# A change to a kernel

A Trainium2 kernel in raw Bass. Each change is traced through the code before it is run; then its result is given, and at the end why.

## The inputs

From the reference program:

~~~python
D_MODEL = 1024
BATCH = 1
SEQ = 512
DEPTH = 2
CHUNK = 64
N_META = 16
EPS = 1e-6
GLA_HEADS = 4
GLA_DV = D_MODEL // 2 // GLA_HEADS
GLA_DK = GLA_DV // 2
GLA_LOWRANK = 16
GLA_TAU = 16.0
FOX_DH = 64
FOX_HEADS = D_MODEL // 2 // FOX_DH
Q_BLOCK = 128
FORGET_BIAS_INIT = 4.0
D_FF = 128 * (-(-8 * D_MODEL // (3 * 128)))
CONV_W = 3
GLA_WIDTH = GLA_HEADS * GLA_DV
FOX_WIDTH = FOX_HEADS * FOX_DH
MIX_WIDTH = GLA_WIDTH + FOX_WIDTH
IN_SIZES = (GLA_HEADS * GLA_DK, GLA_HEADS * GLA_DK, GLA_WIDTH, GLA_WIDTH, GLA_LOWRANK,
            FOX_WIDTH, FOX_WIDTH, FOX_WIDTH, FOX_HEADS)
N_IN = sum(IN_SIZES)
DEPTH_2 = 1
N_HEADS = 8
HEAD_DIM = 128
ATTN_WIDTH = N_HEADS * HEAD_DIM
N_IDX_HEADS = 8
IDX_DIM = 64
TOPK_MAX = 256
CONV_WIDTH = D_MODEL
CONV_K = 3
D_FF_2 = ((8 * D_MODEL // 3 + 255) // 256) * 256
IDX_SCALE = (N_IDX_HEADS ** -0.5) * (IDX_DIM ** -0.5)
PROJ_WIDTH = int(sum(_PROJ_SIZES))
PROJ_SPLITS = [int(s) for s in np.cumsum(_PROJ_SIZES)[:-1]]
def setup_inputs(seed=0):
    out = dict(first_inputs(seed))
    for name, value in second_inputs(seed + 1).items():
        if name != "x":
            out[name + "_2"] = value
    return out
def setup_inputs(seed=0):
    import zlib
    import numpy as np
    out = dict(_drawn_inputs(seed))
    spreads = {}
    factors = {'gla_norm': 3.904, 'norm_mix_g_2': 2.725, 'norm_ffn_g_2': 11.273, 'norm_final_g_2': 8.027}
    for name, (base, spread) in spreads.items():
        noise = np.random.default_rng([zlib.crc32(name.encode()), seed]).standard_normal(out[name].shape)
        drawn = base * np.exp(spread * noise) if base else spread * noise
        out[name] = __import__('jax').numpy.asarray(drawn.astype(out[name].dtype))
    for name, factor in factors.items():
        out[name] = (out[name] * factor).astype(out[name].dtype)
    return out
~~~

## The kernel

This version passes the check below. Parts that the changes do not touch are left out, as marked.

~~~python
from collections import deque
from contextlib import ExitStack
from itertools import zip_longest
import numpy as np
import concourse.bass as bass
from concourse import mybir
F32 = mybir.dt.float32
F32R = mybir.dt.float32r
BF16 = mybir.dt.bfloat16
ALU = mybir.AluOpType
ACT = mybir.ActivationFunctionType
AX = mybir.AxisListType
D = 1024
L = 528
NM = 16
# ... lines 16 to 18 left out
NFF = DFF // 128
TOK = [(0, 16), (16, 128), (144, 128), (272, 128), (400, 128)]
# ... lines 21 to 53 left out
def tiles():
# ... lines 55 to 58 left out
        step = 1024 // cols
# ... lines 60 to 128 left out
    cols, at = [], 0
# ... lines 130 to 150 left out
PLAN = tiles()
ROLE = [role for _, role in PLAN]
SIZE = [nk * sum(n for _, n in cols) for (_, _, _, nk, cols), _ in PLAN]
WIDE = [sum(n for _, n in cols) for (_, _, _, _, cols), _ in PLAN]
AT = {role: i for i, role in enumerate(ROLE)}
TOKEN_MAJOR = ("gk", "gv", "fv", "vv")
# ... lines 157 to 164 left out
def places():
    place, was, early, n, first, run = {}, {}, {}, 0, 0, 0
    last, k = [-1] * (NW * WMAX), 0
    for i, role in enumerate(ROLE):
# ... lines 169 to 183 left out
        before = max(last[at:at + size])
# ... lines 185 to 190 left out
def raw_places():
    at, lay, read, ring, count, n, freed = {}, {}, {}, {}, {}, 0, -1
    last = [-1] * RAW
    for i, role in enumerate(ROLE):
# ... lines 195 to 197 left out
        at[i], ring[i], count[i] = n, i % LOADS, i // LOADS + 1
# ... lines 199 to 205 left out
def weight_places():
    entries, at, made, of_run, ready, size, sums, run = [], {}, [], [], {}, 0, 0, -1
    for i, (entry, role) in enumerate(PLAN):
# ... lines 209 to 239 left out
PLACE, WAS, EARLY = places()
RAWAT, RAWLAY, RAWREAD, RING, LOADED = raw_places()
# ... lines 242 to 252 stand in the diff
    return -(-len(fox_tiles(u)) // 4)
def fox_round(l, u, r):
    return sum(fox_rounds(v) for v in range(u)) + r + l * sum(fox_rounds(v) for v in range(12))
def schedule():
# ... lines 257 to 259 left out
    done = set()
    def step(*what):
        steps.append(what)
# ... lines 263 to 372 left out
    def run(fg, bg=(), rate=lambda: 1.0):
        due, back, alive = 0.0, iter(bg), True
        for _ in fg:
# ... lines 376 to 385 left out
        for _ in back:
# ... lines 387 to 389 left out
    def seven():
# ... lines 391 to 393 left out
        while ROLE[state["next"]][0] == "seven":
            i = state["next"]
            _, f, half, jj, p = ROLE[i]
# ... lines 397 to 458 left out
    def operands(f):
# ... lines 460 to 462 left out
        return [dict(enumerate((("norm7", f, j) for j in range(8)), 2)),
# ... lines 464 to 486 left out
    def attention(l):
# ... lines 488 to 491 left out
        def fg():
# ... lines 493 to 504 left out
                yield from fm(hook=("rms", ("attn", l)), at=6, before={7: ("ffsel", l)}, hold=True)
                held.insert(1, first)
                let_go()
# ... lines 508 to 515 stand in the diff
                    yield
                while role[0] == "gr" and "out" not in done:
                    yield
# ... lines 519 to 530 left out
            for _ in range(5):
# ... lines 532 to 547 left out
        def last_query():
            if ("mix", 4) in done and ("out of", ("fq", l, 3)) in done:
                for what in late:
                    step(*what)
                late.clear()
        def bg():
# ... lines 554 to 577 left out
            while ("fv", l) not in done:
# ... lines 579 to 592 left out
            for u in range(13):
# ... lines 594 to 615 left out
                last_query()
                yield
                if kind == 0 and p:
                    step("nsum", l, p - 1, 0)
                yield
                last_query()
                yield
                if u == 12:
# ... lines 624 to 631 stand in the diff
            done.add(("mix", 7))
        done.difference_update([x for x in done if x in ("state", "out") or x[0] in ("pair", "mix")])
        run(fg(), bg(), lambda: RATE_FOX if "out" in done else RATE_OUT if "state" in done else RATE_STATE)
# ... lines 635 to 676 left out
    def index_and_conv():
        step("idxpads")
        state["spread"] = True
        def fg():
# ... lines 681 to 684 left out
            for _ in range(24):
# ... lines 686 to 691 left out
            for _ in range(16):
# ... lines 693 to 710 left out
    def heads():
        state["spread"] = True
        def fg():
# ... lines 714 to 720 left out
            for _ in range(8 - GATES, 8):
                yield from fm()
        def bg():
            for s in range(34):
# ... lines 725 to 728 left out
                if s < 32:
# ... lines 730 to 733 left out
                    step("ds", s)
# ... lines 735 to 737 left out
                if 2 <= s < 34:
                    step("do", s - 2)
# ... lines 740 to 744 left out
    def plain(n):
        def fg():
            for _ in range(n):
# ... lines 748 to 803 left out
    def mix():
        for _ in range(16):
# ... lines 806 to 851 left out
def banks():
    out, g = {}, 0
    for i, role in enumerate(ROLE):
# ... lines 855 to 873 left out
def tapped():
    out = {}
    for what in STEPS:
        if what[0] == "rest" and ROLE[what[1]][0] == "up" and what[2] == 0:
            _, l, half, jj, which = ROLE[what[1]]
# ... lines 879 to 908 left out
    def one(self):
        self.n += 1
        return self.sem, 1
class Signals:
    def __init__(self, nc, ctx):
        def new(name):
            return ctx.enter_context(nc.semaphore(name))
# ... lines 916 to 925 left out
        self.ft, self.fs = new("ft"), new("fs")
        self.fo, self.nsum = new("fo"), new("nsum")
        self.iw, self.iscore = new("iw"), new("iscore")
        self.dt, self.ds, self.do = new("dt"), new("ds"), new("do")
        self.w_hi, self.a_hi, self.square, self.rms = new("w_hi"), new("a_hi"), new("square"), new("rms")
        self.rms_ln, self.act = new("rms_ln"), new("act")
        self.square_half, self.rms_half, self.rms_pool = new("square_half"), new("rms_half"), new("rms_pool")
        self.tm_act, self.tm_shift, self.meta_in = new("tm_act"), new("tm_shift"), new("meta_in")
# ... lines 934 to 940 stand in the diff
        self.mid_sq, self.qi_hi, self.ki_hi, self.relu = new("mid_sq"), new("qi_hi"), new("ki_hi"), new("relu")
        self.z_hi, self.sig_b, self.conv2 = new("z_hi"), new("sig_b"), new("conv2")
        self.d_hi, self.d_exp, self.d_pt, self.attn = new("d_hi"), new("d_exp"), new("d_pt"), new("attn")
# ... lines 944 to 946 left out
        self.tm_meta = new("tm_meta")
        self.sums_dve, self.seven_in, self.seven_lo = new("sums_dve"), new("seven_in"), new("seven_lo")
        self.mid_sum = new("mid_sum")
        self.last, self.sq_half = new("last"), new("sq_half")
# ... lines 951 to 957 stand in the diff
        self.d_lo, self.d_max, self.d_last, self.d_norm = new("d_lo"), new("d_max"), new("d_last"), new("d_norm")
        self.mixed, self.m_lo, self.final = new("mixed"), new("m_lo"), new("final")
        self.final_pool, self.made = new("final_pool"), new("made")
        self.consts, self.pool, self.sel, self.meta_pool = new("consts"), new("pool"), new("sel"), new("meta_pool")
        self.kzero, self.idxzero, self.vzero = new("kzero"), new("idxzero"), new("vzero")
OWN, LYING = {1: 0, 2: 1, 5: 2, 6: 3}, {7: 0, 4: 1, 3: 2, 8: 3}
class Memory:
    def __init__(self, nc, ctx, nvec):
        def sb(name, shape, dt=F32, c=ctx):
            return c.enter_context(nc.sbuf_tensor(name, shape, dt))
# ... lines 968 to 981 left out
        self.ident = sb("ident", [128, 128])
# ... lines 983 to 985 left out
        self.after = sb("after", [128, 128])
        self.ones = sb("ones", [128, 128])
        self.ind2 = sb("ind2", [128, 2])
        self.both = sb("both", [128, 128])
# ... lines 990 to 996 left out
        self.X = ctx.enter_context(nc.psum_tensor("X", [128, 4, 512], F32))
        with ExitStack() as c:
# ... lines 999 to 1006 left out
            self.fv = sb("fv", [128, 5, 512], F32, c)
# ... lines 1008 to 1021 left out
            with ExitStack() as cf:
                self.negc = sb("negc", [128, 4, L], F32, cf)
# ... lines 1024 to 1026 left out
                    self.woL = sb("woL", [128, 6, 256], F32R, cw)
                self.Sb = sb("Sb", [128, 4, L], F32, cf)
                self.PT = sb("PT", [128, 12, 128], F32, cf)
# ... lines 1030 to 1035 stand in the diff
            self.scratch1 = [flat(t[:, 7:11, :]) for t in scratch]
            self.hidH = sb("hidH", [128, 11, L], F32R, c)
            self.real_high = flat(self.hidH[:, :, :])[:, 32:32 + 11 * 512].rearrange("p (k t) -> p k t", k=11)
# ... lines 1039 to 1047 left out
        with ExitStack() as c:
# ... lines 1049 to 1051 left out
            self.masks = [sb(f"mask{i}", [128, 4 + TOK[i + 1][0] + 128], F32, c) for i in range(4)]
# ... lines 1053 to 1111 left out
        elif p in LYING and f == 2:
            t = self.scratch[LYING[p] % 2][:, 1024 * (LYING[p] // 2):1024 * (LYING[p] // 2) + 1024]
        elif p in LYING:
# ... lines 1115 to 1131 left out
    def psum(self, i, rows=slice(0, 128)):
# ... lines 1133 to 1138 left out
TM_LAST = [i for i, role in enumerate(ROLE) if role[0] in TOKEN_MAJOR and (i + 1 == len(PLAN) or ROLE[i + 1][:-1] != role[:-1])]
TM_CHUNK = {i: n + 1 for n, i in enumerate(i for i, role in enumerate(ROLE) if role[0] in TOKEN_MAJOR)}
TM_NTH = {ROLE[i][:-1]: n + 1 for n, i in enumerate(TM_LAST)}
def pe_program(nc, m, s):
    e = nc.tensor
    X = m.X
# ... lines 1145 to 1175 left out
        elif role[0] in ("down", "d2"):
# ... lines 1177 to 1285 left out
    def tm(i, j):
# ... lines 1287 to 1291 left out
        if c == 0:
            if j == 0:
                if n > 1:
                    e.wait_ge(s.tm_meta, n - 1)
# ... lines 1296 to 1349 left out
        for bank, lo, n in FULL:
# ... lines 1351 to 1365 left out
    def rtok(key):
# ... lines 1367 to 1371 left out
        for j, (t0, _) in enumerate(TOK):
            done = e.matmul(X[:, 2, 2 * j:2 * j + 1], m.rbc[:, t0:t0 + 128], m.ident[:, 0:1], start=True, stop=True)
        done.then_inc(s.rtok_mm, 1)
    BLOCKS = ((0,), (1, 2), (3, 4))
    def gz(l):
# ... lines 1377 to 1379 left out
        e.wait_ge(s.kzero, l + 1)
        for bk, q in (0, 0), (1, 0), (2, 0), (1, 1), (2, 1):
            t0, g = TOK[BLOCKS[bk][q]][0], (96, 32, 64)[bk]
# ... lines 1383 to 1386 left out
    def gb(l, bk):
        e.wait_ge(s.la, 3 * l + bk + 1)
        mt = TOK[BLOCKS[bk][0]][1]
        for q, j in enumerate(BLOCKS[bk]):
# ... lines 1391 to 1401 left out
    def gst(l, c):
        if c == 0:
            e.wait_ge(s.tm_act, 2 * TM_NTH["gv", l])
            e.wait_ge(s.tm_dve, 2 * TM_NTH["gv", l])
            e.wait_ge(s.tm_meta, TM_NTH["gv", l])
# ... lines 1407 to 1409 left out
        for d in range(c, min(c + 2, 5)):
            for pr in range(2):
                for hh in range(2):
                    q = slice(64 * hh, 64 * hh + 64)
                    for hf in range(2 if d else 1):
                        r, at = slice(64 * hf, 64 * hf + 64) if d else slice(0, 16), 256 * (d % 2) + 128 * pr
# ... lines 1416 to 1419 left out
    def go(l, v):
# ... lines 1421 to 1425 left out
        for c in range(9):
            t0, nt = (0, 16) if c == 0 else (16 + 64 * (c - 1), 64)
            if lo <= t0 < lo + n:
                for hh in range(2):
                    q = slice(64 * hh, 64 * hh + 64)
# ... lines 1431 to 1434 left out
    def gn(l, v):
        n = HALVES[v % 2][1]
        if v == 0:
            e.wait_ge(s.gdec_exp, l + 1)
            e.wait_ge(s.tm_meta, TM_NTH["fv", l])
# ... lines 1440 to 1444 left out
    def fs(l, u):
        p, kind, n = u // 3, u % 3, 12 * l + u
# ... lines 1447 to 1453 left out
        if kind == 2:
            e.wait_ge(s.f_meta, 2 * (4 * l + p) + 2)
        pieces, diagonal = [], []
        for i, at in FOX[kind]:
            t0 = TOK[i][0]
# ... lines 1459 to 1463 left out
        if kind == 1:
            pieces.append((TOK[4][0], 0, NM, 400))
        for tq, lo, nk, at in pieces:
            for c, (a, k) in enumerate(((m.qH, m.kH), (m.qH, m.kL), (m.qL, m.kH))):
                for hh in range(2):
                    r = slice(64 * hh, 64 * hh + 64)
                    e.matmul(X[:, hh, at:at + nk], a[r, p % 2, tq:tq + 128], k[r, p % 2, lo:lo + nk], start=(c == at == 0),
                             stop=(c == 2 and at == 400), skip_group_check=True)
        for at, mt in diagonal:
# ... lines 1473 to 1477 left out
    def ft(l, u, r):
        tiles, t = fox_tiles(u)[4 * r:4 * r + 4], fox_round(l, u, r)
        e.wait_ge(s.f_norm, 2 * (12 * l + u) + tiles[-1][0] + 1)
        if (u, r) == (0, 0):
            e.wait_ge(s.gn_ln, 4 * l + 4)
        elif r == 0:
            e.wait_ge(s.f_pt, t)
        elif r == 1:
            if u:
                e.wait_ge(s.f_out, 12 * l + u)
            if u % 3 == 0 and u:
# ... lines 1489 to 1496 stand in the diff
        if u == 0:
# ... lines 1498 to 1503 stand in the diff
        if kind == 0 and p:
# ... lines 1505 to 1520 stand in the diff
            e.wait_ge(s.nsq, 4 * l + p + 1)
        else:
            e.wait_ge(s.n_ln, 2 * (4 * l + p) + 1)
            if p < 3:
                e.wait_ge(s.f_pt, fox_round(l, 3 * p + 3, 1) + 1)
        e.matmul(X[:, 3, 0:264], m.both[:, :], m.osq[:, 264 * q:264 * q + 264], start=True, stop=True).then_inc(s.nsum, 1)
    def iw():
        e.wait_ge(s.psum, NTH["evac", AT["ki",]])
        e.wait_ge(s.mid, 1)
        for i in range(4):
            t0 = TOK[i + 1][0]
            done = e.transpose(X[:, 2, 8 * i:8 * i + 8], m.tmpn[64:72, 2, t0:t0 + 128], m.ident[64:72, 64:72])
        done.then_inc(s.iw, 1)
    def iscore(i, h):
        end = TOK[i + 1][0] + 128
# ... lines 1536 to 1546 left out
        for pair in range(h // 2, (h + heads) // 2):
            for c, (a, k) in enumerate(((m.qiH, m.kiH), (m.qiH, m.kiL), (m.qiL, m.kiH))):
                for bank, lo, nn in parts:
                    for hh in range(2):
                        r = slice(64 * hh, 64 * hh + 64)
# ... lines 1552 to 1556 left out
    def dt(n):
# ... lines 1558 to 1561 left out
        for j in range(i + 2):
            o = X[:, 2, 128 * j:128 * j + 128] if j < 4 else X[:, 1, 0:128]
            done = e.transpose(o, m.Sb2[b][:, TOK[j][0]:TOK[j][0] + 128], m.ident[:, :])
        done.then_inc(s.dt, 1)
    def ds(n):
        h, i = divmod(n, 4)
        end, hb = TOK[i + 1][0] + 128, h % 2
# ... lines 1569 to 1575 left out
        for c, (a, k) in enumerate(((m.q2H, m.k2H), (m.q2H, m.k2L), (m.q2L, m.k2H))):
# ... lines 1577 to 1579 left out
        done.then_inc(s.ds, 1)
    def do(n):
        h, i = divmod(n, 4)
        if n == 0:
            e.wait_ge(s.tm_act, 2 * TM_NTH["vv", 1])
            e.wait_ge(s.tm_dve, 2 * TM_NTH["vv", 1])
            e.wait_ge(s.tm_meta, TM_NTH["vv", 1])
# ... lines 1587 to 1594 left out
        done.then_inc(s.do, 1)
    e.wait_ge(s.consts, 1)
    for _ in range(WARM):
        e.matmul(X[:, 3, 0:128], m.ident[:, :], m.ident[:, :], start=True, stop=True)
    e.wait_ge(s.inputs, 32)
    e.wait_ge(s.consts, 2)
    parts = {"mm": mm, "prod7": prod7, "ffp": ffp, "ffsel": ffsel, "mmhalf": mmhalf, "rmshalf": rmshalf, "tm": tm, "rms": rms, "rmsmid": rmsmid, "rtok": rtok, "gz": gz, "gb": gb, "gdec": gdec, "gst": gst,
             "go": go, "gn": gn, "ft": ft, "fs": fs, "fo": fo, "nsum": nsum, "iw": iw, "is": iscore, "dt": dt, "ds": ds,
             "do": do}
    for kind, *args in STEPS:
        if kind in parts:
# ... lines 1606 to 1608 left out
def act_program(nc, m, s, XT, W):
    e = nc.scalar
    X = m.X
    own = Tally(s.act)
# ... lines 1613 to 1618 left out
    def split(i, q, parts):
# ... lines 1620 to 1634 left out
        e.activation(m.high(i)[:, c], m.raw(i)[:, c], ACT.Copy).then_inc(s.w_hi, 1)
    def operand_high(out, h, g):
        e.activation(out, h, ACT.Copy, scale=g).then_inc(s.a_hi, 1)
# ... lines 1638 to 1669 left out
    def xm(l, j):
        if l:
            e.activation(m.xm[:, j, :], m.hT[:, j, 0:32], ACT.Copy, scale=m.vc(("attn", l), j)).then_inc(s.meta_in, 1)
    def gains():
        e.wait_ge(s.vecs, 16)
    def ffc(l):
        i = AT["ffglr", l]
        e.wait_ge(s.chunk, i + 1)
        e.activation(halves(m.osq[:, :]), m.pair(i)[:, :, 0:264], ACT.Copy).then_inc(s.ffc, 1)
# ... lines 1679 to 1701 left out
    def prepmid(j):
# ... lines 1703 to 1706 left out
        e.activation(m.aH[:, j, NM:L], h, ACT.Copy, scale=m.gains[:, j:j + 1]).then_inc(*own.one())
        operand_high(m.aH[:, j, 0:NM], meta, m.vc("mix2", j))
        e.activation(m.xm[:, j, 0:NM], meta, ACT.Copy, scale=m.vc("mix2", j)).then_inc(s.meta_in, 1)
        one, both = (m.tmpn[:, 0, NM:L], m.rbc) if j == 0 else (m.tmpn[:, 1, NM:L], m.tmpn[:, 2, :])
# ... lines 1711 to 1734 left out
    def tmout(i, j):
# ... lines 1736 to 1739 left out
        if j == 0:
            e.wait_ge(s.rtok, RTOK["mid",] if role[0] == "vv" else RTOK["attn", role[1]])
            e.wait_ge(s.tm_raw, 4 * TM_CHUNK[i])
            if n > 1:
                e.wait_ge(s.tm_meta, n - 1)
            if role[0] == "vv":
                e.wait_ge(s.z_in, 8)
            for t in range(1, 4):
                r = slice(32 * t, 32 * t + 16)
                e.activation(meta_part(m, t), X[r, 3, 0:256], ACT.Copy, scale=m.rtok[r, 0:1]).then_inc(s.tm_shift, 1)
# ... lines 1750 to 1756 left out
    def rest(i, q):
        role = ROLE[i]
        if role[0] == "fk":
# ... lines 1760 to 1763 left out
            e.activation(m.kH[:, p % 2, :], m.tmpn[:, 1, :], ACT.Copy).then_inc(s.k_hi, 1)
        elif role[0] == "fq":
# ... lines 1766 to 1769 left out
            e.activation(m.qH[:, p % 2, :], m.tmpn[:, 2, :], ACT.Copy).then_inc(s.q_hi, 1)
# ... lines 1771 to 1785 left out
        elif role[0] == "up":
            _, l, half, jj, which = role
            o = NM if l else 0
            n, col, slot = hid_nth(role) + jj, 11 * half + jj + NFF * which, 2 * (jj % 2) + which
# ... lines 1790 to 1800 left out
            elif q == 3:
                e.wait_ge(s.gated, n + 1)
                e.activation(hid_tile(m, l, jj)[0], av, ACT.Copy).then_inc(s.hid_hi, 1)
        elif role[0] == "ki":
            e.wait_ge(s.psum, NTH["evac", i])
            e.activation(m.kiH[0:64, :], m.tmpn[0:64, 2, :], ACT.Copy).then_inc(s.ki_hi, 1)
            e.activation(m.kiH[64:128, :], m.tmpn[0:64, 2, :], ACT.Copy).then_inc(s.ki_hi, 1)
        elif role[0] == "qi":
            j = role[1]
            e.wait_ge(s.psum, NTH["evac", i])
            e.activation(m.qiH[:, j, :], m.prod[:, j % 2, 0:512], ACT.Copy).then_inc(s.qi_hi, 1)
        elif role[0] == "cc" and q == 0:
# ... lines 1813 to 1817 left out
            e.activation(m.yv[:, b, :], m.prod[:, b, 16:L], ACT.Copy, scale=m.vc(("cw2", 2), j)).then_inc(s.conv2, 1)
        elif role[0] == "cb" and q == 0:
            j = role[1]
            e.wait_ge(s.z_in, j + 1)
            e.activation(m.zH[:, j, :], m.yv[:, j % 2, :], ACT.Copy).then_inc(s.z_hi, 1)
# ... lines 1823 to 1827 left out
        elif role[0] == "dk":
            h = role[1]
            e.wait_ge(s.psum, NTH["evac", i])
            if h >= 2:
                e.wait_ge(s.ds, 4 * h - 4)
            e.activation(m.k2H[:, h % 2, :], m.tmpn[:, 1, :], ACT.Copy).then_inc(s.d_hi, 1)
        elif role[0] == "dq":
            h = role[1]
            e.wait_ge(s.psum, NTH["evac", i])
            e.activation(m.q2H[:, h % 2, :], m.tmpn[:, 1, 0:512], ACT.Copy).then_inc(s.d_hi, 1)
        elif role[0] == "ya":
            j = role[1]
            e.wait_ge(s.mixed, j + 1)
            e.activation(m.mH[:, j, :], m.sga[:, j, :], ACT.Copy).then_inc(s.m_hi, 1)
        elif role[0] == "g2":
            _, half, jj = role
# ... lines 1844 to 1848 left out
            elif q == 2:
                e.wait_ge(s.gated, n + 1)
                e.activation(m.hid2H[:, jj, :], m.Gt[:, b, :], ACT.Copy).then_inc(s.hid_hi, 1)
    def high7(f, p):
# ... lines 1853 to 1855 left out
        e.activation(m.seven_operand(f, p)[0], m.seven_source(f, p), ACT.Copy).then_inc(s.seven_hi, 1)
    def p1st(f, half, jj):
# ... lines 1858 to 1864 left out
        e.activation(m.pair_out(f, jj, 0)[:, 0:n], m.G[BANK[i]][:, 0, 0:n], ACT.Copy).then_inc(s.sums_act, 1)
    def p5th(f, half, jj):
# ... lines 1867 to 1872 left out
        e.activation(m.pair_out(f, jj, 1)[:, n:2 * n], m.G[BANK[i]][:, 1, 0:n], ACT.Copy).then_inc(s.sums_act, 1)
    def u2nd(f, half, jj):
        i, n = AT["seven", f, half, jj, 6], STAGE[f][1]
        e.wait_ge(s.chunk, i + 1)
        e.activation(m.pair_out(f, jj, 1)[:, 0:n], m.G[BANK[i]][:, 0, 0:n], ACT.Copy).then_inc(s.sums_act, 1)
    def c21(f, half, jj):
        i, n = AT["seven", f, half, jj, 4], STAGE[f][1]
        e.wait_ge(s.chunk, i + 1)
        e.activation(m.pair_out(f, jj, 0)[:, n:2 * n], m.G[BANK[i]][:, 0, 0:n], ACT.Copy).then_inc(s.sums_act, 1)
    def conv7(f, half, jj, which):
        n, col, slot = nth7(f, half, jj), 11 * half + jj + NFF * which, 2 * (jj % 2) + which
# ... lines 1884 to 1891 left out
        e.activation(m.Av[:, slot, o:L], m.Hs[:, slot, 2 + o:L + 2], ACT.Identity, scale=m.vc(("cw", f, 2), col),
# ... lines 1893 to 1903 left out
    def hidh7(f, half, jj):
# ... lines 1905 to 1908 left out
        e.activation(high, product, ACT.Copy).then_inc(s.hid_hi, 1)
# ... lines 1910 to 1929 left out
    def attin(h):
        e.wait_ge(s.attn, 4 * h + 4)
        if h == 0:
            e.wait_ge(s.ds, 32)
# ... lines 1934 to 1936 left out
    def gla(l, bk):
        n = 3 * l + bk + 1
        js = BLOCKS[bk]
        mt, w = TOK[js[0]][1], 256 * len(js)
# ... lines 1941 to 1948 left out
    def gb(l, bk):
        n = 3 * l + bk + 1
        js = BLOCKS[bk]
        mt, w = TOK[js[0]][1], 256 * len(js)
# ... lines 1953 to 1966 left out
    def gn(l, v):
        n = HALVES[v % 2][1]
        r = m.Sb[:, 0:2, 0:n]
# ... lines 1970 to 1976 left out
    def fsum(l):
        e1 = m.mixT[0:8, 6, :]
        e.wait_ge(s.fsum, 3 * l + 1)
        lnexp()
        e.activation(e1, m.ffT[:, :], ACT.Abs).then_inc(*own.one())
        e.wait_ge(own.sem, own.n)
# ... lines 1983 to 1988 stand in the diff
        e.wait_ge(s.ft, t + 1)
        if n and r == 0:
            e.wait_ge(s.fo, 2 * n)
        e.activation(flat(m.PT[:, 4 * r:4 * r + nt, :]), X[:, 2 + r % 2, 0:128 * nt], ACT.Copy).then_inc(s.f_pt, 1)
    def fs(l, u):
        kind, n = u % 3, 12 * l + u
        lnexp()
        for hh in range(2):
            row, sc = m.Sb[:, fox_row(u) + hh, :], m.sm[:, :, 2 * (n % 4) + hh]
            e.wait_ge(s.f_max, 2 * n + hh + 1)
            if kind == 0:
                e.activation(row[0:16, 144:160], row[0:16, 144:160], ACT.Exp, bias=sc[0:16, 4:5], scale=-1.0,
                             accum_out=sc[0:16, 5:6]).then_inc(*own.one())
                e.activation(row[:, 160:432], row[:, 160:432], ACT.Exp, bias=sc[:, 7:8], scale=-1.0,
                             accum_out=sc[:, 8:9]).then_inc(*own.one())
            main = row[:, 0:TOK[FOX[kind][0][0]][0] + 128]
            e.activation(main, main, ACT.Exp, bias=sc[:, 0:1], scale=-1.0, accum_out=sc[:, 2:3]).then_inc(s.f_exp, 1)
    def fo(l, u):
        p, kind, n = u // 3, u % 3, 12 * l + u
        lo, nq = TOK[kind + 2] if kind else (0, 272)
        e.wait_ge(s.fo, 2 * n + 2)
        e.activation(m.mixT[:, 4 + p, lo:lo + nq], X[:, 3, 0:nq], ACT.Copy).then_inc(s.f_out, 1)
    def nsq(l, p):
        e.wait_ge(s.f_out, 12 * l + 3 * p + 3)
# ... lines 2013 to 2015 left out
    def nsum(l, p, q):
        n = 2 * (4 * l + p) + q + 1
        row = m.osq[:, 264 * q:264 * q + 264]
        e.wait_ge(s.nsum, n)
        lnexp()
        e.activation(row, X[:, 3, 0:264], ACT.Ln, scale=1.0 / 64, bias=m.epsc[:, 0:1]).then_inc(s.n_ln, 1)
# ... lines 2022 to 2024 left out
    def iscore(i, h):
        n, b = 8 * i + h, h % 2
        end = TOK[i + 1][0] + 128
# ... lines 2028 to 2033 left out
    def dt(n):
        nt = min(n % 4 + 2, 4)
        e.wait_ge(s.dt, n + 1)
        if n >= 2:
            e.wait_ge(s.do, n - 1)
        e.activation(flat(m.PT2[:, n % 2, 0:nt, :]), X[:, 2, 0:128 * nt], ACT.Copy).then_inc(s.d_pt, 1)
    def ds(n):
        end = TOK[n % 4 + 1][0] + 128
        row, sc = m.Sb2[n % 2][:, 0:end], m.sm2[:, :, n % 8]
        e.wait_ge(s.d_max, n + 1)
        lnexp()
        e.activation(row, row, ACT.Exp, bias=sc[:, 0:1], scale=-1.0, accum_out=sc[:, 2:3]).then_inc(s.d_exp, 1)
    def do(n):
        h, i = divmod(n, 4)
        e.wait_ge(s.do, n + 1)
        e.activation(m.attnT[:, h, 128 * i:128 * i + 128], X[:, 3, 0:128], ACT.Copy).then_inc(s.attn, 1)
    for j in range(0, 8, 2):
        e.dma_start(m.hT[:, j, NM:L], XT[128 * j:128 * j + 128, :]).then_inc(s.x[j], 16)
        if j == 0:
            e.dma_start(m.raw(0)[:, 0:512], first_weights(W)[:, 0:512]).then_inc(s.first, 16)
    lnexp()
# ... lines 2055 to 2061 stand in the diff
def piece(i, q, parts):
    if i in EARLY:
        return slice(512 * q, min(512 * q + 512, SIZE[i]))
    return slice(q * SIZE[i] // parts, (q + 1) * SIZE[i] // parts)
# ... lines 2066 to 2069 left out
def token_major_out(m, role, j):
    if role[0] == "vv":
        return m.vv[:, j, 512 * role[1]:512 * role[1] + 512]
    return {"gk": m.gk, "gv": m.gv, "fv": m.fv}[role[0]][:, j, :]
# ... lines 2074 to 2079 left out
def dve_program(nc, m, s):
    e = nc.vector
    X = m.X
    own = Tally(s.dve)
# ... lines 2084 to 2178 left out
    def tmout(i, j):
        role, n, w = ROLE[i], TM_NTH[ROLE[i][:-1]], WIDE[i]
        if j == 0:
            out, r = token_major_out(m, role, 0)[0:16], m.rtok[0:16, 0:1]
            if role[0] in ("fv", "vv"):
                e.wait_ge(s.vzero if role[0] == "vv" else s.kzero, 1 if role[0] == "vv" else role[1] + 1)
# ... lines 2185 to 2189 left out
            if w == 512:
                e.tensor_tensor(out[:, 256:512], meta_part(m, 1), meta_part(m, 3), ALU.add).then_inc(s.tm_meta, 1)
            else:
# ... lines 2193 to 2195 left out
                e.tensor_tensor(out, out, meta_part(m, 3), ALU.add).then_inc(s.tm_meta, 1)
# ... lines 2197 to 2209 left out
    def evac(i):
# ... lines 2211 to 2213 left out
        else:
# ... lines 2215 to 2217 left out
            e.wait_ge(s.kzero, l + 1)
            scaled(i, m.ffT[:, :], slice(0, 8)).then_inc(*own.one())
            for g in (32, 64):
                scaled(i, m.glrT[g:g + 16, :], slice(g, g + 16)).then_inc(*own.one())
            scaled(i, m.glrT[96:112, :], slice(96, 112)).then_inc(s.psum, 1)
# ... lines 2223 to 2237 left out
        elif role[0] in ("part", "whole", "out", "down", "mo", "d2"):
# ... lines 2239 to 2243 left out
        elif role[0] == "up":
            _, l, half, jj, which = role
# ... lines 2246 to 2248 left out
        elif role[0] == "ki":
            e.wait_ge(s.rms, RMS["rmsmid",])
            scaled(i, m.tmpn[0:72, 2, :], slice(0, 72)).then_inc(s.psum, 1)
# ... lines 2252 to 2287 left out
    def rest(i, q):
# ... lines 2289 to 2310 left out
        elif role[0] == "up":
            _, l, half, jj, which = role
            o = NM if l else 0
            n, col, slot = hid_nth(role) + jj, 11 * half + jj + NFF * which, 2 * (jj % 2) + which
# ... lines 2315 to 2322 left out
            elif q == 2:
                e.wait_ge(s.gate, n + 1)
                e.wait_ge(s.taps, TAPPED[n, 0])
                e.tensor_tensor(av, av, m.Av[:, slot - 1, o:L], ALU.mult).then_inc(s.gated, 1)
            elif q == 4:
                e.wait_ge(s.hid_hi, n + 1)
                high, low, _ = hid_tile(m, l, jj)
# ... lines 2330 to 2382 left out
        elif role[0] == "g2":
            _, half, jj = role
# ... lines 2385 to 2434 left out
    def conv7(f, half, jj, which):
        n, col, slot = nth7(f, half, jj), 11 * half + jj + NFF * which, 2 * (jj % 2) + which
# ... lines 2437 to 2442 left out
        e.scalar_tensor_tensor(out=av, in0=m.Hs[:, slot, o:L], scalar=m.vc(("cw", f, 0), col), in1=av,
# ... lines 2444 to 2462 left out
    def last(half):
        i = len(PLAN) - 1
        c = slice(NM + 256 * half, NM + 256 * half + 256)
# ... lines 2466 to 2471 left out
    def store(half, j):
        c = slice(NM + 256 * half, NM + 256 * half + 256)
# ... lines 2474 to 2482 left out
    def gla(l, bk):
        n = 3 * l + bk + 1
        js = BLOCKS[bk]
        mt, w = TOK[js[0]][1], 256 * len(js)
# ... lines 2487 to 2490 left out
    def gb(l, bk):
        n = 3 * l + bk + 1
        js = BLOCKS[bk]
        mt, w = TOK[js[0]][1], 256 * len(js)
# ... lines 2495 to 2497 left out
        if bk == 0:
            e.wait_ge(s.tm_act, 2 * TM_NTH["gk", l])
            e.wait_ge(s.tm_dve, 2 * TM_NTH["gk", l])
            e.wait_ge(s.tm_meta, TM_NTH["gk", l])
# ... lines 2502 to 2525 left out
    def gn(l, v):
# ... lines 2527 to 2531 left out
        for hh in range(2):
            h = 2 * (v // 2) + hh
            e.scalar_tensor_tensor(out=m.mixT[:, h, lo:lo + n], in0=X[:, hh, 0:n], scalar=m.vc(("gla", l), h),
                                   in1=m.Sb[:, hh, 0:n], op0=ALU.mult, op1=ALU.mult).then_inc(s.mix_gla, 1)
# ... lines 2536 to 2545 left out
    def fs(l, u):
        p, kind, n = u // 3, u % 3, 12 * l + u
        for hh in range(2):
            row, sc, nv = m.Sb[:, fox_row(u) + hh, :], m.sm[:, :, 2 * (n % 4) + hh], m.negc[:, 2 * (p % 2) + hh, :]
# ... lines 2550 to 2554 left out
            else:
                before = u - 2 if kind == 2 else u - 1 if kind == 0 else u - 3
                e.wait_ge(s.ft, fox_round(l, max(before, 0), fox_rounds(max(before, 0)) - 1) + 1)
            if kind == 0:
                e.tensor_tensor_reduce(row[0:16, 144:160], X[0:16, hh, 144:160], nv[0:16, 0:16], 1.0, 3e38, ALU.add, ALU.min,
                                       sc[0:16, 4:5]).then_inc(*own.one())
                e.tensor_tensor_reduce(row[:, 160:432], X[:, hh, 160:432], nv[:, 0:272], 1.0, 3e38, ALU.add, ALU.min,
                                       sc[:, 7:8]).then_inc(*own.one())
            if kind == 2:
                e.wait_ge(s.f_meta, 2 * (4 * l + p) + hh + 1)
                e.tensor_tensor_reduce(row[:, NM:L], X[:, hh, 0:512], nv[:, NM:L], 1.0, sc[:, 1:2], ALU.add, ALU.min,
                                       sc[:, 0:1]).then_inc(s.f_max, 1)
            else:
                end = TOK[FOX[kind][0][0]][0] + 128
                e.tensor_tensor_reduce(row[:, 0:end], X[:, hh, 0:end], nv[:, 0:end], 1.0, 3e38, ALU.add, ALU.min,
                                       sc[:, 0:1]).then_inc(s.f_max, 1)
    def fmeta(l, u):
        p, n = u // 3, 12 * l + u
        for hh in range(2):
            later, sl = m.Sb[:, fox_row(u + 1) + hh, :], m.sm[:, :, 2 * ((n + 1) % 4) + hh]
            e.wait_ge(s.fs, 2 * n + hh + 1)
            e.wait_ge(s.ft, fox_round(l, u - 1, fox_rounds(u - 1) - 1) + 1)
            e.tensor_tensor_reduce(later[:, 0:16], X[:, hh, 400:416], m.negc[:, 2 * (p % 2) + hh, 0:16], 1.0, 3e38, ALU.add,
                                   ALU.min, sl[:, 1:2]).then_inc(s.f_meta, 1)
# ... lines 2579 to 2585 stand in the diff
            e.reciprocal(sc[:, 9:10], sc[:, 8:9]).then_inc(*own.one())
# ... lines 2587 to 2595 stand in the diff
        e.scalar_tensor_tensor(out=mx, in0=mx, scalar=m.vc(("fox", l), p), in1=m.osq[:, :], op0=ALU.mult,
                               op1=ALU.mult).then_inc(s.mix_fox, 1)
    def iw():
        e.wait_ge(s.iw, 1)
        e.tensor_scalar(flat(m.wtok[:, :, :]), X[:, 2, 0:32], IDX_SCALE, None, ALU.mult).then_inc(s.wtok, 1)
    def iscore(i, h):
        n, b = 8 * i + h, h % 2
        end = TOK[i + 1][0] + 128
        sc, w = m.masks[i][:, 4:4 + end], m.wtok[:, i, h:h + 1]
        e.wait_ge(s.relu, n + 1)
        if h == 0:
            e.wait_ge(s.wtok, 1)
            e.tensor_scalar(sc, m.rel[:, b, 0:end], w, None, ALU.mult).then_inc(s.scored, 1)
        else:
            e.wait_ge(s.scored, n)
            e.scalar_tensor_tensor(out=sc, in0=m.rel[:, b, 0:end], scalar=w, in1=sc, op0=ALU.mult,
                                   op1=ALU.add).then_inc(s.scored, 1)
    def itri(i):
        end = TOK[i + 1][0] + 128
# ... lines 2615 to 2617 left out
    def top(i, r):
        end, b = TOK[i + 1][0] + 128, r % 2
# ... lines 2620 to 2628 left out
    def mask(i):
        end = TOK[i + 1][0] + 128
# ... lines 2631 to 2635 left out
    def dt(n):
        if n % 4 == 3:
            e.wait_ge(s.dt, n + 1)
            e.wait_ge(s.do, n - 1)
            e.tensor_copy(m.PT2[:, n % 2, 4, :], X[:, 1, 0:128]).then_inc(s.d_last, 1)
    def ds(n):
        i, b = n % 4, n % 2
        end = TOK[i + 1][0] + 128
# ... lines 2644 to 2646 left out
        e.wait_ge(s.ds, n + 1)
# ... lines 2648 to 2652 left out
    def dn(n):
        end = TOK[n % 4 + 1][0] + 128
        row, sc = m.Sb2[n % 2][:, 0:end], m.sm2[:, :, n % 8]
        e.wait_ge(s.d_exp, n + 1)
        e.reciprocal(sc[:, 3:4], sc[:, 2:3]).then_inc(*own.one())
        e.wait_ge(own.sem, own.n)
        e.tensor_scalar(row, row, sc[:, 3:4], None, ALU.mult).then_inc(s.d_norm, 1)
    parts = {"norm7": norm7, "sum7": sum7, "low7": low7, "c11": c11, "c22": c22, "c12": c12, "conv7": conv7, "gate7": gate7,
# ... lines 2661 to 2663 left out
             "iw": iw, "is": iscore, "itri": itri, "top": top, "mask": mask, "dt": dt, "ds": ds, "dn": dn}
    for kind, *args in STEPS:
        if kind in parts:
            parts[kind](*args)
def pool_program(nc, m, s, CS, W, SU):
    e = nc.gpsimd
    own = Tally(s.pool)
    before = [own.sem, 0]
    def ordered():
        if before[1]:
            e.wait_ge(before[0], before[1])
    def constant(t, first, base=None, value=None, op=None):
        ordered()
        e.memset(t, first).then_inc(*own.one())
        before[:] = [own.sem, own.n]
        if op is not None:
            ordered()
            e.affine_select(out=t, in_=t, compare_op=op, fill=value, base=base, pattern=[[-1, 128]],
                            channel_multiplier=1).then_inc(*own.one())
            before[:] = [own.sem, own.n]
    def xm(l, j):
        if l == 0:
            ordered()
# ... lines 2687 to 2691 left out
    def store(half, j):
        if j not in BY_POOL:
            return
        c = slice(NM + 256 * half, NM + 256 * half + 256)
        ordered()
# ... lines 2697 to 2699 left out
        ordered()
# ... lines 2701 to 2703 left out
        before[:] = [s.final_pool, 2 * half + BY_POOL.index(j) + 1]
    def zeros(l):
        if l:
# ... lines 2707 to 2712 stand in the diff
    def make(n):
        to, size, (at, of_sums), add = MADE[n]
        out = SU[to:to + size].rearrange("(p n) -> p n", p=128)
# ... lines 2716 to 2722 left out
    def fsum(l):
        ordered()
# ... lines 2725 to 2735 left out
    def idxpads():
        e.wait_ge(s.chunk, AT["down", 1, 1, 7] + 1)
        for i in range(3):
            constant(m.masks[i][:, 0:4], 1e38)
        ordered()
        e.memset(m.masks[3][:, 0:4], 1e38).then_inc(s.idxzero, 1)
        before[:] = [s.idxzero, 1]
    def rtok(key):
        if key == ("mid",):
            ordered()
# ... lines 2746 to 2749 left out
    e.memset(m.ident[:, :], 0.0).then_inc(*own.one())
    e.wait_ge(own.sem, own.n)
    e.affine_select(out=m.ident[:, :], in_=m.ident[:, :], compare_op=ALU.not_equal, fill=1.0, base=0, pattern=[[-1, 128]],
                    channel_multiplier=1).then_inc(s.consts, 1)
    before[:] = [s.consts, 1]
    constant(m.identb[:, :], 0.0, 0, 1.0, ALU.not_equal)
    constant(m.trimask[:, :], 0.0, 0, -BIG, ALU.is_ge)
    constant(m.trib[:, :], 0.0, 0, BIG, ALU.is_ge)
    constant(m.after[:, :], 1.0, 0, 0.0, ALU.is_gt)
    constant(m.after[64:128, 0:64], 0.0)
    constant(m.ones[:, :], 1.0)
    constant(m.ind2[:, :], 0.0)
    constant(m.ind2[0:64, 0:1], 1.0)
    constant(m.ind2[64:128, 1:2], 1.0)
    constant(m.both[:, :], 0.0)
    constant(m.both[0:64, 0:64], 1.0)
    constant(m.both[64:128, 64:128], 1.0)
    ordered()
    e.memset(m.epsc[:, :], EPS).then_inc(s.consts, 1)
    before[:] = [s.consts, 2]
    ordered()
    e.memset(m.sel[:, :], 0.0).then_inc(*own.one())
    before[:] = [own.sem, own.n]
    for t in range(4):
        for c, n, row in (0, 8, 0), (32, 16, 8), (64, 16, 8), (96, 16, 8):
            ordered()
            done = e.affine_select(out=m.sel[32 * t:32 * t + 32, c:c + n], in_=m.sel[32 * t:32 * t + 32, c:c + n],
                                   compare_op=ALU.not_equal, fill=1.0, base=-row, pattern=[[-1, n]], channel_multiplier=1)
# ... lines 2778 to 2785 left out
        if kind in parts:
# ... lines 2787 to 2834 left out
        if kind in parts:
# ... lines 2836 to 2854 left out
        at = 0
# ... lines 2856 to 2864 left out
    at = 0
# ... lines 2866 to 2891 left out
    sums = nc.dram_tensor("sums", (2, 8, L), F32, kind="Internal").ap()
# ... lines 2893 to 2895 left out
~~~

## The check

Each version is built for the chip and then run in the instruction-level simulator with its race detector on. The run must end, and the outputs must be finite and agree with the reference within bounds. A version can fail by a data race, a semaphore race, a deadlock, NaN or inf, wrong values, a read of memory that it has not written, or a refusal by the build. The simulator fills memory that was never written with NaN and refuses most reads of bytes that still belong to an earlier tile.

## Change 1, to the kernel above

~~~diff
--- before.py
+++ after.py
@@ -242,11 +242,15 @@
 ENTRIES, WEIGHT_AT, MADE, MADE_FOR, READY, SUMS_SIZE = weight_places()
 FOX = ((1, 0), (2, 160)), ((3, 0),), ((4, 0),)
 def fox_tiles(u):
+    out = [(hh, i, j, at + TOK[j][0]) for hh in range(2) for i, at in FOX[u % 3] for j in range(1, i + 1)]
+    return out + [(1, 0, 0, 0)] + [(1, 0, -1, 144)] * (u % 3 == 0)
+def fox_products(u):
     out = []
-    for hh in range(2):
-        for i, at in FOX[u % 3]:
-            out += [(hh, i, -1, 144)] * (i == 1) + [(hh, i, j, at + TOK[j][0]) for j in range(i + 1)]
-    return out
+    for i, _ in FOX[u % 3]:
+        out += [(i, 1), (i, 0)] + [(i, j) for j in range(2, i + 1)]
+    return out + [(0, -1)] * (u % 3 == 0)
+def fox_meta_row(u, hh, i, j):
+    return 32 * (2 * hh + i - 1) if u % 3 == 0 and j == 0 else 64 * hh
 def fox_row(u):
     return 2 * (u % 3 == 1)
 def fox_rounds(u):
@@ -508,8 +512,10 @@
             yield from tm(hook=("rtok", ("attn", l)))
             yield from tm()
             yield from tm()
-            for _ in range(4):
+            for n in range(4):
                 yield from fm()
+                if n:
+                    step("fvmeta", l, n)
             for role in ("gr", 0), ("gr", 1), ("fk", 2), ("fq", 2), ("gr", 2), ("gr", 3), ("fk", 3), ("fq", 3):
                 assert ROLE[state["next"]] == (role[0], l, role[1])
                 while role[0] == "fk" and ("pair", role[1] - 2) not in done:
@@ -624,8 +630,10 @@
                     step("nsum", l, 3, 1)
                 for r in range(fox_rounds(u) if u < 12 else 0):
                     step("ft", l, u, r)
-                    if kind == 0 and p and r == 2:
-                        step("nsum", l, p - 1, 1)
+                    last_query()
+                    yield
+                if u < 12 and kind == 0 and p:
+                    step("nsum", l, p - 1, 1)
                     last_query()
                     yield
             step("ftail", l, 3)
@@ -934,7 +942,7 @@
         self.k_hi, self.q_hi, self.ffc = new("k_hi"), new("q_hi"), new("ffc")
         self.gz_ln, self.gb_exp, self.gdec_exp = new("gz_ln"), new("gb_exp"), new("gdec_exp")
         self.sigm, self.go_sq, self.gn_ln, self.gn_exp = new("sigm"), new("go_sq"), new("gn_ln"), new("gn_exp")
-        self.f_exp, self.f_pt, self.f_out = new("f_exp"), new("f_pt"), new("f_out")
+        self.f_exp, self.f_pt, self.f_out, self.fvmeta = new("f_exp"), new("f_pt"), new("f_out"), new("fvmeta")
         self.nsq, self.n_ln, self.n_exp, self.fsum_ln = new("nsq"), new("n_ln"), new("n_exp"), new("fsum_ln")
         self.conv0, self.gate, self.hid_hi = new("conv0"), new("gate"), new("hid_hi")
         self.sums_act, self.seven_hi = new("sums_act"), new("seven_hi")
@@ -951,7 +959,7 @@
         self.k_lo, self.q_lo = new("k_lo"), new("q_lo")
         self.la, self.kd, self.state, self.mix_gla, self.gated_mix = new("la"), new("kd"), new("state"), new("mix_gla"), new("gated_mix")
         self.fsum, self.f_max, self.f_norm, self.mix_fox = new("fsum"), new("f_max"), new("f_norm"), new("mix_fox")
-        self.f_meta = new("f_meta")
+        self.f_meta, self.f_pmeta = new("f_meta"), new("f_pmeta")
         self.taps, self.gated, self.hid_lo = new("taps"), new("gated"), new("hid_lo")
         self.qi_lo, self.ki_lo, self.wtok, self.scored = new("qi_lo"), new("ki_lo"), new("wtok"), new("scored")
         self.top, self.mask, self.prod, self.z_in, self.z_lo = new("top"), new("mask"), new("prod"), new("z_in"), new("z_lo")
@@ -1030,6 +1038,7 @@
                 self.osq = sb("osq", [128, L], F32, cf)
                 self.sm = sb("sm", [128, 10, 8], F32, cf)
                 self.wau = sb("wau", [113, 256], F32, cf)
+                self.pfox = sb("pfox", [128, 3, 128], F32, cf)
         with ExitStack() as c:
             with ExitStack() as c1:
                 scratch = [sb("lying0", [128, 11, L], F32, c1), sb("lying1", [128, 11, L], F32, c1)]
@@ -1489,8 +1498,11 @@
                 e.wait_ge(s.n_ln, 2 * (4 * l + u // 3) - 1)
         else:
             e.wait_ge(s.f_pt, t - 1)
-        for q, (hh, _, _, at) in enumerate(tiles):
-            done = e.transpose(X[:, 2 + r % 2, 128 * q:128 * q + 128], m.Sb[:, fox_row(u) + hh, at:at + 128], m.ident[:, :])
+        if tiles[-1][2] <= 0:
+            e.wait_ge(s.f_pmeta, 2 * (12 * l + u) + 2)
+        for q, (hh, _, j, at) in enumerate(tiles):
+            source = m.Sb[:, fox_row(u) + hh, at:at + 128] if j > 0 else m.pfox[:, u % 2 if j == 0 else 2, :]
+            done = e.transpose(X[:, 2 + r % 2, 128 * q:128 * q + 128], source, m.ident[:, :])
         done.then_inc(s.ft, 1)
     def fo(l, u):
         p, kind, n = u // 3, u % 3, 12 * l + u
@@ -1498,6 +1510,7 @@
             e.wait_ge(s.tm_act, 2 * TM_NTH["fv", l])
             e.wait_ge(s.tm_dve, 2 * TM_NTH["fv", l])
             e.wait_ge(s.tm_meta, TM_NTH["fv", l])
+            e.wait_ge(s.fvmeta, 3 * l + 3)
             e.wait_ge(s.gn_ln, 4 * l + 4)
         else:
             e.wait_ge(s.f_out, n)
@@ -1505,16 +1518,18 @@
             e.wait_ge(s.n_ln, 2 * (4 * l + p))
         e.wait_ge(s.f_pt, fox_round(l, u, fox_rounds(u) - 1) + 1)
         tiles = fox_tiles(u)
-        one = len(tiles) // 2
-        for q in range(one):
-            _, i, j, _ = tiles[q]
+        slot = {(hh, i, j): q for q, (hh, i, j, _) in enumerate(tiles)}
+        products = fox_products(u)
+        for i, j in products:
             at = 0 if j < 0 or kind else TOK[i][0]
             nq = NM if j < 0 else 128
             for hh in range(2):
                 c = 128 * p + 64 * hh
-                done = e.matmul(X[64 * hh:64 * hh + 64, 3, at:at + nq], m.fv[:, max(j, 0), c:c + 64],
-                                m.PT[:, one * hh + q, 0:nq], start=(j <= 0), stop=(j < 0 or j == i))
-                if q == one - 1:
+                t = slot[hh, i, j] if j > 0 else slot[1, 0, j]
+                r = slice(0, 128) if j > 0 else slice(fox_meta_row(u, hh, i, j), fox_meta_row(u, hh, i, j) + NM)
+                done = e.matmul(X[64 * hh:64 * hh + 64, 3, at:at + nq], m.fv[r, max(j, 0), c:c + 64], m.PT[r, t, 0:nq],
+                                start=(j == 1 or j < 0), stop=(j < 0 or (j == i > 1) or (j == 0 and i == 1)))
+                if (i, j) == products[-1]:
                     done.then_inc(s.fo, 1)
     def nsum(l, p, q):
         if q == 0:
@@ -1983,6 +1998,9 @@
         e.activation(e1, e1, ACT.Exp, scale=-1.0).then_inc(*own.one())
         e.wait_ge(own.sem, own.n)
         e.activation(e1, e1, ACT.Ln, bias=m.ones[0:8, 0:1]).then_inc(s.fsum_ln, 1)
+    def fvmeta(l, t):
+        e.wait_ge(s.tm_meta, TM_NTH["fv", l])
+        e.activation(m.fv[32 * t:32 * t + 16, 0, :], m.fv[0:16, 0, :], ACT.Copy).then_inc(s.fvmeta, 1)
     def ft(l, u, r):
         n, t = 12 * l + u, fox_round(l, u, r)
         nt = len(fox_tiles(u)[4 * r:4 * r + 4])
@@ -2055,7 +2073,7 @@
     parts = {"high7": high7, "p1st": p1st, "p5th": p5th, "u2nd": u2nd, "c21": c21, "conv7": conv7, "silu7": silu7, "hidh7": hidh7, "split": split, "prep": prep, "xm": xm, "gains": gains, "ffc": ffc, "sq": sq, "rms": rms, "prepmid": prepmid, "last": last, "rmshalf": rmshalf, "rmsmid": rmsmid, "rmsend": rmsend, "midln": midln, "midexp": midexp,
              "tmout": tmout, "rest": rest, "evac": evac, "mixin": mixin, "attin": attin, "gla": gla, "gb": gb, "gdec": gdec,
              "go": go, "gn": gn, "fsum": fsum, "ft": ft, "fs": fs, "fo": fo, "nsq": nsq, "nsum": nsum, "is": iscore, "dt": dt,
-             "ds": ds, "do": do}
+             "ds": ds, "do": do, "fvmeta": fvmeta}
     for kind, *args in STEPS:
         if kind in parts:
             parts[kind](*args)
@@ -2579,7 +2597,7 @@
     def fn(l, u, hh):
         kind, n = u % 3, 12 * l + u
         row, sc = m.Sb[:, fox_row(u) + hh, :], m.sm[:, :, 2 * (n % 4) + hh]
-        main = row[:, 0:TOK[FOX[kind][0][0]][0] + 128]
+        main = row[:, NM:TOK[FOX[kind][0][0]][0] + 128]
         e.wait_ge(s.f_exp, 2 * n + hh + 1)
         if kind == 0:
             e.reciprocal(sc[0:16, 6:7], sc[0:16, 5:6]).then_inc(*own.one())
@@ -2587,9 +2605,21 @@
         e.reciprocal(sc[:, 3:4], sc[:, 2:3]).then_inc(*own.one())
         e.wait_ge(own.sem, own.n)
         if kind == 0:
-            e.tensor_scalar(row[0:16, 144:160], row[0:16, 144:160], sc[0:16, 6:7], None, ALU.mult).then_inc(*own.one())
-            e.tensor_scalar(row[:, 160:432], row[:, 160:432], sc[:, 9:10], None, ALU.mult).then_inc(*own.one())
+            e.tensor_scalar(row[:, 176:432], row[:, 176:432], sc[:, 9:10], None, ALU.mult).then_inc(*own.one())
         e.tensor_scalar(main, main, sc[:, 3:4], None, ALU.mult).then_inc(s.f_norm, 1)
+        if u >= 2:
+            e.wait_ge(s.ft, fox_round(l, u - 2, fox_rounds(u - 2) - 1) + 1)
+        elif l:
+            e.wait_ge(s.ft, fox_round(l, 0, 0))
+        if hh == 0:
+            e.wait_ge(s.kzero, l + 1)
+        if kind == 0:
+            e.tensor_scalar(m.pfox[0:16, 2, 64 * hh:64 * hh + NM], row[0:16, 144:160], sc[0:16, 6:7], None,
+                            ALU.mult).then_inc(*own.one())
+            at = fox_meta_row(u, hh, 2, 0)
+            e.tensor_scalar(m.pfox[:, u % 2, at:at + NM], row[:, 160:176], sc[:, 9:10], None, ALU.mult).then_inc(*own.one())
+        at = fox_meta_row(u, hh, 1, 0)
+        e.tensor_scalar(m.pfox[:, u % 2, at:at + NM], row[:, 0:NM], sc[:, 3:4], None, ALU.mult).then_inc(s.f_pmeta, 1)
     def ftail(l, p):
         mx = m.mixT[:, 4 + p, :]
         e.wait_ge(s.n_exp, 4 * l + p + 1)
@@ -2707,6 +2737,8 @@
             e.wait_ge(s.chunk, AT["down", l - 1, 1, 7] + 1)
         constant(m.glrT[32:64, :], 1.0)
         constant(m.glrT[64:128, :], 1.0)
+        ordered()
+        constant(m.pfox[:, :, :], 0.0)
         ordered()
         e.memset(m.fv[:, 0, :], 0.0).then_inc(s.kzero, 1)
         before[:] = [s.kzero, l + 1]
~~~

### Trace

1. Hunks in order.
- `fox_tiles` is regrouped: per-head token tiles first, then one shared meta tile `(1,0,0,0)`, plus `(1,0,-1,144)` for kind 0. `fox_products` and `fox_meta_row` are new.
- Schedule: `fvmeta` steps for n=1..3. `nsum(l,p-1,1)` moves after the `ft` loop.
- Semaphores `fvmeta` and `f_pmeta`; buffer `pfox` [128,3,128] F32, 1536 B per partition, inside `cf`.
- PE `ft`: wait on `f_pmeta`, source `Sb` or `pfox`. PE `fo`: wait on `fvmeta`, K=16 products in bank 3.
- ACT `fvmeta` and its table entry.
- DVE `fn`: `main` starts at NM; meta columns go to `pfox`.
- Pool `zeros`: clears `pfox` before `kzero`.

2. Tile counts. Kind 0: per head (1,1) at 0+16=16, (2,1) at 176, (2,2) at 304; six, plus two, gives 8, so 2 rounds. Kind 1: 2·3+1=7, 2 rounds. Kind 2: 2·4+1=9, 3 rounds, the last with one tile. `PT` has 12 slots. ACT copies `128 * nt` columns per round, at most 512, one bank.

3. Does any code rely on kind 0 having three rounds? The old `r == 2` hook for `nsum` would never fire, but it is replaced by `if u < 12 and kind == 0 and p`. PE `nsum(l,p-1,1)` writes bank 3, which round 1 of u=3p used. Its wait is `fox_round(l, 3 * p + 3, 1) + 1` with its own p, so exactly round 1 of that u has been copied out. `fo(3p)` then waits `n_ln >= 2*(4l+p)`, which is that `nsum`'s Ln. Round 1 waits `n_ln` at 2(4l+u//3)-1, the q=0 Ln. Bank 3 stays serialised.

4. `f_norm` in `ft`. Kind 0 round 0 ends on tile 3, head 1, so it waits +2. Kind 2 round 0 holds four head-0 tiles and waits +1; round 1 waits +2. For meta tiles, `tiles[-1][2] <= 0` is true in kind 0 round 1 (j=-1), kind 1 round 1 and kind 2 round 2 (j=0). These are the rounds that read `pfox`, and each waits `2*(12l+u)+2`. `fn` raises `f_pmeta` once per head, two per u, so the count matches.

5. Columns. Kind 0 main is 0:144, meta queries are at 144:160, the second block at 160:432. `fn` scales 16:144 and 176:432 in place. It puts 0:16, 160:176 and the 144:160 corner into `pfox`, with `sc[3]`, `sc[9]` and `sc[6]`. All three reciprocals precede `e.wait_ge(own.sem, own.n)`. Places: head 0 at 0 and 32, head 1 at 64 and 96; the corner in slot 2 at 0 and 64. `fo` reads rows `fox_meta_row(...)` of the transposed tile; for j=-1 the function gives 64·hh. Writer and reader agree.

6. Could `pfox` hold NaN in the transpose? Only some columns are written, and slot 2 only on partitions 0..15. Pool's `constant(m.pfox[:, :, :], 0.0)` precedes the `kzero` memset with `ordered()` between, and `fn` for hh=0 waits `kzero >= l+1`. Stale columns 32 and 96 in kinds 1 and 2 are finite, and their rows are never multiplied.

7. Reuse of `pfox`. `fn(u)` overwrites slot u%2 last read by `ft(u-2)`; it waits that u's last round. Slot 2 was read by u-3, earlier on PE, where the Trainium skill states matmuls complete in program order. For l=1, u<2, the wait is `fox_round(1,0,0)`, all of layer 0. Pool's clear in layer 1 follows the `chunk` of the last down product, after every layer-0 transpose and, through `f_pmeta`, every DVE write.

8. `Sb` reuse: DVE now reads meta columns after `f_norm`. Does a later `fs` or `fmeta` overwrite them early? Both are DVE instructions and wait the last `ft` round of the former user. That round itself waited `f_pmeta`, so the reads are finished by semaphore and not only by queue order. `fmeta(u)` waits `ft(u-1)` likewise.

9. `fvmeta`: ACT copies rows 0:16 of `fv[:,0]` to 32, 64, 96 after `tm_meta`. The clear precedes through `kzero`, which DVE waits before it writes meta. A partition shift at these starts has a neighbour in the `kiH[64:128]` copy from 0:64. PE `fo` at u=0 waits `3*l+3`; there are three increments per layer.

10. Might ACT meet `fvmeta` too late in step order and deadlock with `fo(0)`? The third step follows the fourth `fm`, before the first `gr`. The foreground holds at `gr` until "out" is in `done`, and `ft(0,0)` waits `gn_ln >= 4l+4`, so GLA outputs precede fox work. Where exactly bg emits `fo(0)` is left out. DVE's meta add belongs to the third `tm`, before these `fm` steps; the trailing of `tmout` is left out too.

11. Products in bank 3. Kind 0 order: (1,1) start, (1,0) stop at columns 16:144; (2,1) start, (2,0), (2,2) stop at 144:272; (0,-1) start and stop at 0:16. A start clears the bits of bank × quadrants, so is any group open then? None: each closes before the next starts, and the heads occupy different quadrants. Kinds 1 and 2: (i,1) start, (i,0), then to (i,i) stop.

12. Row tiles: the Trainium skill warns that TensorE writes from different row tiles into one bank × quadrant collide. (1,0) uses rows 0 and 64, (2,0) rows 32 and 96. Between small products into one quadrant stands a full 128-row product, which occupies every row group and so overlaps each small tile. The two heads' small products write partitions 0:64 and 64:128, different quadrants. The final (0,-1) follows the full (2,2), and the next use of bank 3 waits `f_out`. `lhsT` and `rhs` share starts 0/32/64/96; `gz` already uses 96.

13. `fo` increments at `products[-1]`, once per head, so ACT's `2*n+2` holds. `PT` overwriting still waits `fo >= 2*n`. Space: 1536 B in `cf`; the total cannot be formed from the printed lines. Later tensors over the same bytes follow the fox results through the out projection.

14. Weighing: no fault follows from the printed lines. The riskiest new access is the K=16 product on `pfox`-derived rows and shifted `fv` rows; `f_pmeta`, `kzero` and `e.wait_ge(s.fvmeta, 3 * l + 3)` close it. What remains is the unseen step order and space. The forecast is that the change passes.

Verdict before the run: it passes the check (chance of passing: 77 in 100).

### Result

The version failed with a data race.

~~~text
PsumBankConflict: PSUM bank conflict (core 0): PE WRITE(X) and the earlier PE WRITE(X) both use PSUM bank 7, partitions 0-31, and nothing orders them: the earlier instruction is PE instruction #826 and engine PE is only synchronized with PE instructions through #817. PSUM collision: two Tensor Engine matmuls from different row tiles (stationary operands at SBUF partitions 0 and 32, tiling mode 32x64) write the same PSUM bank quadrant (partitions 0-63 and 0-63) without ordering. The PE array runs different row tiles of one tiling mode concurrently; on trn2 this is NRT error 1004 (PSUM_COLLISION) at 4 or more fp32 columns per matmul and silently wrong sums at 1-2 columns.
Prior Instruction I-1013 :  PE Matmult out=[dt.float32@X_set+1552:[[2048, 64], [1, 128]]] in=[dt.float32@PT_set+768:[[1536, 16], [1, 128]], dt.float32@fv_set:[[2560, 16], [1, 64]]] start_tensor_calc=False stop_tensor_calc=True tile_size=(32, 64) tile_position=(0, 0) 
Current Instruction I-1017 :  PE Matmult out=[dt.float32@X_set+1680:[[2048, 64], [1, 128]]] in=[dt.float32@PT_set+49920:[[1536, 16], [1, 128]], dt.float32@fv_set+81920:[[2560, 16], [1, 64]]] start_tensor_calc=False stop_tensor_calc=False tile_size=(32, 64) tile_position=(32, 0) 
~~~

## Trying a fix

The earlier write is PE instruction #826, and PE is synchronized with PE only through #817. In `fo`, kind 0, I-1013 is product (1, 0) of head 0: `fox_meta_row` gives row 0, columns 16:144. After (1, 0) of head 1 and the two (2, 1) products, I-1017 is (2, 0) of head 0: row 32, columns 144:272. Both write partitions 0-63 of bank 7; the full-row (2, 1) pair is no completion wait. `fox_meta_row` set this off; head 1 repeats it with rows 64 and 96, and (0, -1), back at rows 0 and 64, after (2, 0). A completion wait must separate the groups. Moving (0, -1) before (2, 1) leaves one crossing; shared rows would return kind 0 to three rounds. The build has no free semaphore, so `fvmeta` also counts this.

~~~diff
--- before.py
+++ after.py
@@ -248,6 +248,6 @@
     out = []
     for i, _ in FOX[u % 3]:
-        out += [(i, 1), (i, 0)] + [(i, j) for j in range(2, i + 1)]
-    return out + [(0, -1)] * (u % 3 == 0)
+        out += [(i, 1), (i, 0)] + [(i, j) for j in range(2, i + 1)] + [(0, -1)] * (i == 1)
+    return out
 def fox_meta_row(u, hh, i, j):
     return 32 * (2 * hh + i - 1) if u % 3 == 0 and j == 0 else 64 * hh
@@ -1511,5 +1511,5 @@
             e.wait_ge(s.tm_dve, 2 * TM_NTH["fv", l])
             e.wait_ge(s.tm_meta, TM_NTH["fv", l])
-            e.wait_ge(s.fvmeta, 3 * l + 3)
+            e.wait_ge(s.fvmeta, 7 * l + 3)
             e.wait_ge(s.gn_ln, 4 * l + 4)
         else:
@@ -1524,4 +1524,6 @@
             at = 0 if j < 0 or kind else TOK[i][0]
             nq = NM if j < 0 else 128
+            if (i, j) == (2, 0):
+                e.wait_ge(s.fvmeta, 7 * l + p + 4)
             for hh in range(2):
                 c = 128 * p + 64 * hh
@@ -1530,4 +1532,6 @@
                 done = e.matmul(X[64 * hh:64 * hh + 64, 3, at:at + nq], m.fv[r, max(j, 0), c:c + 64], m.PT[r, t, 0:nq],
                                 start=(j == 1 or j < 0), stop=(j < 0 or (j == i > 1) or (j == 0 and i == 1)))
+                if j < 0 and hh:
+                    done.then_inc(s.fvmeta, 1)
                 if (i, j) == products[-1]:
                     done.then_inc(s.fo, 1)
~~~

Head 1's (0, -1) completes after every row-0 and row-64 product of that `fo`, and its increment orders them before (2, 0). `fvmeta` rises by three on ACT and four on PE per layer, giving 7 * l + 3 and 7 * l + p + 4; layer 1's ACT increments follow layer 0's PE ones through `kzero` and `tm_meta`. No group is open when (0, -1) starts. Risks are the shared count and a later fault this stop hid; passing is likely. Chance of passing: 82 in 100.

The patched version passed the check.

The run confirms the wait on `fvmeta`, counted on head 1's (0, -1); no chip ran it. It orders the row-0 and row-64 products before (2, 0) and keeps two rounds. "Shared rows would return kind 0 to three rounds" and "must" are false: a 64-row product per head, against values zeroed for the other block, needs no extra transposed tile and no wait between the groups, though it needs a second copy of the meta values. "The build has no free semaphore" rests on no printed line.

## Why change 1 failed

The deciding rule is in the Trainium skill's PSUM page and in the message: different row tiles of one tiling mode may not write one bank quadrant at once, and software must synchronise them. Before the change every product of `fo` contracted all 128 rows, so no two row tiles met there.

Unsynchronised row tiles of one tiling mode that write one bank quadrant harm a chip (error 1004 at 4 or more fp32 columns per matmul). Whether the full-height product between these two already keeps them apart there is not settled.

The trace in hindsight. Step 12 went wrong. It found the row tiles and closed the suspicion with "Between small products into one quadrant stands a full 128-row product, which occupies every row group and so overlaps each small tile."

That a full-height matmul orders the small ones around it was assumed; no printed line waits. The program order cited in step 7 does not suffice across row tiles: the Trainium skill's tensor engine page shows matmuls of different row groups starting about 4 ns apart. Looking inside the `for i, j in products` loop for a wait between (1, 0) and (2, 0) would have shown none.

The same reasoning wrongly cleared (0, -1), rows 0:16, after (2, 0), rows 32:48. That pair was likely a further conflict (the order was not run with a wait before (2, 0) alone); the patched version issues (0, -1) before (2, 1). Step 14 then closed the K=16 products with `f_pmeta`, `kzero` and `fvmeta`, which in the failing version order their operands and not their writes to PSUM. The tile and round counts in step 2 recount correctly.

To carry over. When a change narrows a matmul's contraction rows, list the row tile of every product into the same PSUM bank and quadrant; if two of one tiling mode differ, look for a semaphore between them, and do not count an intervening full-height matmul as one.
